# A change to a kernel

A Trainium2 kernel in raw Bass. Each change is traced through the code before it is run; then its result is given, and at the end why.

## The inputs

From the reference program:

~~~python
D_MODEL = 1024
BATCH = 1
SEQ = 1024
DEPTH = 1
N_MEM = 256
A_HEADS = 4
A_HEAD_DIM = 64
A_V_DIM = 2 * A_HEAD_DIM
B_GROUPS = ((128, 1), (512, 4), (2048, 16))
B_HEADS_PER_GROUP = 4
B_HEAD_DIM = 128
C_HEADS = 4
C_HEAD_DIM = 128
N_BRANCHES = 3
BRANCH_WIDTH = 512
D_FF = -(-8 * D_MODEL // (3 * 256)) * 256
Q_BLOCK = 128
EPS = 1e-6
ALIBI_MAX_BIAS = 8.0
A_QK_COLS = A_HEADS * 2 * A_HEAD_DIM
A_V_COLS = A_HEADS * A_V_DIM
B_COLS = len(B_GROUPS) * B_HEADS_PER_GROUP * B_HEAD_DIM
C_Q_COLS = C_HEADS * C_HEAD_DIM
IN_SIZES = (A_QK_COLS, A_QK_COLS, A_V_COLS, B_COLS, B_COLS, B_COLS, C_Q_COLS)
D_IN = sum(IN_SIZES)
DEPTH_2 = 2
MEM_LEN = 256
HEAD_DIM = 64
N_MIX_HEADS = D_MODEL // HEAD_DIM
N_MEM_HEADS = 4
N_TOK_HEADS = N_MIX_HEADS - N_MEM_HEADS
TOK_WIDTH = N_TOK_HEADS * HEAD_DIM
MEM_WIDTH = N_MEM_HEADS * HEAD_DIM
MIX_WIDTH = TOK_WIDTH + MEM_WIDTH
Q_LORA = 384
KV_LORA = 256
QK_NOPE = 64
QK_ROPE = 32
V_DIM = HEAD_DIM
QK_DIM = QK_NOPE + QK_ROPE
CONV_W = 4
def setup_inputs(seed=0):
    out = dict(first_inputs(seed))
    for name, value in second_inputs(seed + 1).items():
        if name != "x":
            out[name + "_2"] = value
    return out
def setup_inputs(seed=0):
    import zlib
    import numpy as np
    out = dict(_drawn_inputs(seed))
    spreads = {}
    factors = {'norm_mix': 3.367,
     'b_gate': 8.0,
     'a_q_norm': 5.952,
     'a_k_norm': 6.366,
     'a_lambda_k1': 8.0,
     'a_lambda_q2': 8.0,
     'a_subln': 6.578,
     'b_q_norm': 8.0,
     'b_k_norm': 8.0,
     'mem_norm': 8.0,
     'c_q_norm': 8.0,
     'c_k_norm': 8.0,
     'norm_ffn': 3.95,
     'mem_2': 3.108,
     'mla_q_norm_2': 8.0,
     'mla_w_uq_2': 2.713,
     'mla_kv_norm_2': 8.0,
     'lru_conv_b_2': 6.271,
     'lru_b_rgate_2': 64.0,
     'lru_b_igate_2': 64.0,
     'w_mem_kv_2': 2.995,
     'ln_g_2': 3.972,
     'ln_b_2': 3.506}
    for name, (base, spread) in spreads.items():
        noise = np.random.default_rng([zlib.crc32(name.encode()), seed]).standard_normal(out[name].shape)
        drawn = base * np.exp(spread * noise) if base else spread * noise
        out[name] = __import__('jax').numpy.asarray(drawn.astype(out[name].dtype))
    for name, factor in factors.items():
        out[name] = (out[name] * factor).astype(out[name].dtype)
    return out
~~~

## The kernel

This version passes the check below. Parts that the changes do not touch are left out, as marked.

~~~python
import math
from contextlib import ExitStack
import numpy as np
import concourse.bass as bass
from concourse import mybir
from concourse.alu_op_type import AluOpType as ALU
F = mybir.dt.float32
R = mybir.dt.float32r
I32 = mybir.dt.int32
ACT = mybir.ActivationFunctionType
AX = mybir.AxisListType
T = 1024
EPS = 1e-6
LAMBDA_INIT = 0.8 - 0.6 * math.exp(-0.3 * 0)
ALPHA = 4.0 ** 0.25
# ... lines 16 to 18 left out
GATE_ORDER = (0, 2, 1)
# ... lines 20 to 22 left out
def weight_plan():
# ... lines 24 to 30 left out
    for part in ("v0", "qk0", "qk1", "qk2", "v2", "qk3"):
# ... lines 32 to 50 left out
    f0 = 0
    for nf in FFN_PARTS:
# ... lines 53 to 95 left out
class Rec:
    pass
class Place:
    def __init__(self, i, ps, use, filled, drained):
        self.i, self.ps = i, ps
        self.full, self.read, self.before = (filled, use), (drained, use), (drained, use - 1)
class Banks:
    def __init__(self, every, ids):
        self.every, self.ids, self.i = every, ids, 0
    def take(self):
        i = self.ids[self.i]
        self.i = (self.i + 1) % len(self.ids)
        ps, filled, drained, used = self.every[i]
        used[0] += 1
        return Place(i, ps, used[0], filled, drained)
class Slots:
    def __init__(self, bufs):
        self.bufs, self.free, self.i = bufs, [[] for _ in bufs], 0
    def take(self):
        i = self.i
        self.i = (i + 1) % len(self.bufs)
        return i, self.bufs[i], flat(self.free[i])
def flat(*signals):
    out = []
    for s in signals:
        if isinstance(s, list):
            out += flat(*s)
        elif s is not None:
            out.append(s)
    return out
class Waits:
    def __init__(self, e, step):
        self.e, self.seen, self.step, self.steps, self.last = e, {}, step, 0, (step, 0)
    def wait_ge(self, sem, value):
        if self.seen.get(sem.name, 0) < value:
            self.seen[sem.name] = value
            self.e.wait_ge(sem, value)
    def wait_each(self, signals):
        for s in signals:
            self.wait_ge(*s)
    def sig(self, signal):
        self.last = signal
        return signal[0]
    def inner(self):
        self.steps += 1
        self.last = (self.step, self.steps)
        return self.step
def build(nc, d):
# ... lines 144 to 149 left out
    with ctx:
        sems, counted = {}, {}
        def semaphore(name):
# ... lines 153 to 155 left out
        def signal(name, by=1):
            counted[name] = counted.get(name, 0) + by
            return (semaphore(name), counted[name])
        work = []
        def emit(kind, r=None):
            work.append((kind, r))
        BASE = 16512
        KB = 1024
# ... lines 164 to 171 left out
        H = SPL + 32 * KB
# ... lines 173 to 177 left out
        hhi = at("hhi", [8, T], R, H)
        hlo = at("hlo", [8, T], R, H + 32 * KB)
        def rest(name, shape, dtype, off):
            n = 4 * int(np.prod(shape))
            assert REST + off + n <= END, (name, REST + off + n - END)
            return at(name, shape, dtype, REST + off)
        every = [(ctx.enter_context(nc.psum_tensor(f"ps{i}", [128, 512], F)), semaphore(f"filled{i}"),
                  semaphore(f"drained{i}"), [0]) for i in range(8)]
        DB_ALL, DB_TWO = Banks(every, (0, 1, 2, 3, 4, 7)), Banks(every, (0, 1))
        DB = DB_ALL
# ... lines 188 to 206 left out
        ws = {"loaded": 0, "split": 0, "used": 0}
# ... lines 208 to 227 left out
        def w_split():
# ... lines 229 to 236 left out
            def part(o):
                r = Rec()
                cut = slice(o, min(o + step, n))
                r.raw, r.hi, r.lo, r.free = raw[b][:, cut], h[:, cut], l[:, cut], free
                r.loaded = (semaphore(f"raw{b}"), 16 * (i // 2 + 1))
                r.hi_done, r.lo_done = signal("w_hi"), signal("w_lo")
                spl_done[i] = r.lo_done
                emit("w_split", r)
                if o + step >= n:
                    raw_free[b] = [r.lo_done]
                    w_load()
# ... lines 248 to 251 left out
        def w_pump(chunk=-1):
            if w_todo and chunk < 0:
                w_todo.pop(0)[1]()
            while w_todo and w_todo[0][0] <= chunk:
                w_todo.pop(0)[1]()
        def open_extra(name, offs, *free):
            extra_bufs[:] = [(rest(f"xhi_{name}{i}", [2048], R, o), rest(f"xlo_{name}{i}", [2048], R, o + 8 * KB))
                             for i, o in enumerate(offs)]
            extra_free[:] = flat(*free)
            w_split()
            w_split()
            w_pump(ws["split"])
        class Chunk:
            def __init__(self):
                self.i = ws["used"]
                ws["used"] += 1
                if self.i == 0:
                    w_split()
                w_pump(self.i)
                self.split = spl_done[self.i]
                self.bufs = bufs_of(self.i)
            def part(self, j):
                o = sum(part_size(p) for p in plan[self.i][:j])
                p = plan[self.i][j]
                n = part_size(p)
                return tuple(w[:, o:o + n].rearrange("p (k c) -> p k c", k=p[2]) for w in self.bufs)
            def done(self, full):
                if self.i in ring:
                    spl_free[ring[self.i]] = [full]
                    w_split()
        pend = []
        def tick():
            for g in list(pend):
                if next(g, 0) == 0:
                    pend.remove(g)
        def views(pair, cut):
            return tuple((lambda k, w=w: w[:, k, cut]) for w in pair)
# ... lines 289 to 297 stand in the diff
            return place.full
        st_n = [0]
        def stat(n):
            if st_n[0] + n > 384:
# ... lines 302 to 324 left out
        def row_T(src, t, ready, dst=None, unmix=False):
# ... lines 326 to 330 left out
            nk = src.shape[-1] // 128
# ... lines 332 to 372 left out
        h_at = {}
# ... lines 374 to 423 left out
        def qk_evac(t, place, dh, outs, done):
# ... lines 425 to 433 left out
            ss = stat(q.nseg)
# ... lines 435 to 552 left out
        def unit(comps, ready, scale, nblk, ew, V, post, finish, btok=None, vready=(), v_at=None):
# ... lines 554 to 618 left out
        DB = DB_TWO
# ... lines 620 to 696 left out
        def projV0(j):
# ... lines 698 to 707 left out
            for s in range(2):
                by_tok = bV0[s][:, :, :].rearrange("p x (s r) -> p r (x s)", r=4)
                for hf in range(2):
# ... lines 711 to 713 left out
                    strip = evac(p, [(by_tok[:, 2 * hf:2 * hf + 2, :], b)], b_free)
# ... lines 715 to 750 left out
        for h in range(4):
            for qt in range(8):
                q, k, tb = aq[h % 2], ak[h % 2], atab[h % 2]
                res, at_ = key_order(qt)
# ... lines 755 to 786 left out
            if i < 24:
                return (0, 0, 9, 2, 2, 2, 2, 1)[i - 16]
            return 0 if i < 25 else 1 if i < 32 else 4
        attA.run(a_units, lag_t=2, lag_v=1, fill=a_fill, fill_n=a_fill_n)
# ... lines 791 to 802 stand in the diff
                def split_out():
                    for c in range(4):
                        r = Rec()
                        r.src, r.hi, r.lo = orw[:, c, :], ohi[:, c, :], olo[:, c, :]
                        r.free = flat(gm["load"], b_read, gm["branch"])
                        r.hi_done, r.lo_done = signal("out_hi"), signal("out_lo")
                        emit("out_split", r)
                    osp[:] = [r.lo_done]
# ... lines 811 to 816 left out
                for dd in range(8):
# ... lines 818 to 821 left out
                    for hf in range(2):
# ... lines 823 to 825 left out
                        mm3(r.gate, r.gate.ps[:, :], views(ch.part(0), slice(0, 128)), views(hpair, r.cut), 8, ch.split)
                        r.si, r.t, r.t_free = scr.take()
                        r.bias = hb_gate[:, g * 8 + dd:g * 8 + dd + 1]
                        emit("gate_tanh", r)
                        gm["gate"] = r.gate.full
                        halves.append(r)
                        yield
# ... lines 833 to 838 stand in the diff
                            gm["branch"] = mm3(r.branch, r.branch.ps[:, :], views(ch.part(1), slice(0, 128)),
                                               views((ohi, olo), r.cut), 4, ch.split, osp)
                            r.mix, r.first, r.mix_free = mix[:, dd_, r.cut], first, flat(b_free) if first else []
# ... lines 842 to 848 stand in the diff
        gate_gen = gates()
        TB = TB_THREE
        attB = Att([x[:, :] for x in bE], [x[:, :] for x in bPT], [x[:, :] for x in bO], SB2, OB)
        for s_ in (attB.E, attB.PT, attB.O):
            s_.free = [list(a_done) for _ in s_.bufs]
# ... lines 854 to 909 left out
        DB = DB_ALL
        drain(gate_gen)
        x1 = rest("x1", [8, T], F, 48 * KB)
        t_x1 = {t: load(f"xb{t}", x1[:, t, :], mixed_rows(d["x"], t), osp, gm["branch"]) for t in range(8)}
        gbf = rest("gbf", [T], F, 0)
# ... lines 915 to 932 stand in the diff
                if j not in got:
# ... lines 934 to 940 stand in the diff
                for j in range(2):
                    chs = chunks[j]
                    for t in range(t0, t0 + 4):
# ... lines 944 to 951 stand in the diff
                        tick()
                    if t0:
                        for ch in chs():
# ... lines 955 to 971 stand in the diff
            r = Rec()
            r.src, r.junk, r.ss, r.n, r.loaded = x1[:, t, :], sqf[:, :], stat(1), T, flat(x1_done[t], osp)
            row_sq(r)
            yield
            r.out, r.gain, r.free = xsf[t % 2][:, :], gbf[:, :], flat(t_gbf, xsf_free[t % 2])
            row_scale(r)
# ... lines 978 to 1031 stand in the diff
            def x2_row(t):
                x2_st[t] = store("x2", mixed_rows(d["x2"], t), x1[:, t, :], x1_done[t])
# ... lines 1034 to 1045 stand in the diff
        kv_tok = [None, None]
        def x2_free():
            return flat(x2_st[7], list(x2_last.values()))
        for l in range(2):
            ch = Chunk()
            for s in range(2):
                p = DB.take()
# ... lines 1053 to 1060 left out
            drain(tok_groups(ch, 0, 2, 8, (m2h, m2l), 256, ev))
# ... lines 1062 to 1098 left out
        for c, n in ((0, 256), (1, 256), (2, 160)):
# ... lines 1100 to 1105 left out
            drain(tok_groups(ch, 0, 8, 8, hpair, n, ev, h_at[7]))
            ch.done(ch.last)
        ch = Chunk()
# ... lines 1109 to 1118 left out
        gT = rest("gT", [8, T], F, 0)
        g_tok = {}
# ... lines 1121 to 1136 left out
        h_free = [m]
        DB = DB_TWO
# ... lines 1139 to 1186 left out
        mem_us = mem_units(kv[0], kv_tok[0], qm_tok)
# ... lines 1188 to 1238 left out
        attN.run(mem_us, lag_t=2, lag_v=2, fill=proj0, fill_n=lambda i: 4 if i == 0 else 0 if i < 32 else 2)
# ... lines 1240 to 1267 left out
        us = [u for pair in pairs for u in pair]
        attM.run(us, lag_t=2, fill=fills_m(), fill_n=1, lag_v=2)
        c_dead = us[-1].v_full
        m_fin = us[-1].fin
        w_eager[0] = False
        DB = DB_ALL
# ... lines 1274 to 1286 stand in the diff
                if j == 0:
                    sums[t] = stat(2)
                r.place, r.o, r.sum, r.before = p, res[:, t, j * 512:(j + 1) * 512], sums[t][:, j:j + 1], t_res[t]
                emit("ln_add", r)
# ... lines 1291 to 1296 stand in the diff
                emit("ln_stats", r)
                yield
                r.done = signal("ln_row")
# ... lines 1300 to 1306 stand in the diff
        ln_tok, h1_st, h1_last = {}, {}, {}
        def h1_row(t, done):
            ln_tok[t] = done
# ... lines 1310 to 1316 stand in the diff
        for hf in range(2):
            cut = slice(hf * 512, hf * 512 + 512)
            for s in range(2):
                p = DB.take()
                mq_last = mm3(p, p.ps[:, :], views(chq.part(0), sl(s * 128, 128)), views(hpair, cut), 8, chq.split,
                              h_at[4 * hf + 3])
                got.append((p, qm[:, s, cut]))
# ... lines 1324 to 1333 left out
        up = rest("up", [1028], F, 32 * KB)
# ... lines 1335 to 1350 left out
        mem_us = mem_units(kv[0], qm_tok, t_kv1b)
        att_steps = attL.steps(mem_us, 2)
        DB = DB_TWO
# ... lines 1354 to 1369 left out
        left = iter(())
        t_pad = t_pad0
        lru_prev = free1
        for s in range(6):
# ... lines 1374 to 1387 left out
            drain(left)
# ... lines 1389 to 1396 left out
            for gi, (dst, bias) in enumerate(((rg, ex), (ig, zq))):
                for hf in range(2):
                    r = Rec()
                    r.cut = slice(hf * 512, hf * 512 + 512)
                    r.place, r.w, r.conv, r.free = DB.take(), lw[:, s, gi, :], L.conv, prev
# ... lines 1402 to 1404 left out
                    m = r.place.full
                if gi == 0:
                    next(att_steps, None)
# ... lines 1408 to 1427 stand in the diff
                                                   ("out", "h1", "x2", "kv1", "outB"))] + t_outC + t_outA
        block = ctx.enter_context(nc.Block())
        @block.sync
        def _(e):
            w = Waits(e, None)
            for kind, r in work:
                if kind == "w_load":
                    w.wait_each(r.raw_free)
                    e.dma_start(raw[r.buf][:, 0:r.n], r.src).then_inc(r.landed[0], 16)
                elif kind in ("load", "store"):
                    w.wait_each(r.after)
                    e.dma_start(r.dst, r.src).then_inc(r.landed[0], 16)
# ... lines 1440 to 1442 left out
        def _(e):
            w = Waits(e, None)
            def mm3_run(r):
# ... lines 1446 to 1452 stand in the diff
                return x
            def turn(place, blocks, rows=128):
                for j, b in enumerate(blocks):
                    x = e.transpose(place.ps[0:rows, j * 128:(j + 1) * 128], b, ident[:, :])
                return x
            for kind, r in work:
                if kind == "mm3":
                    w.wait_ge(*r.place.before)
                    w.wait_ge(*r.split)
                    w.wait_each(r.operands)
# ... lines 1463 to 1465 left out
                elif kind == "row_T":
                    w.wait_ge(*r.place.before)
                    w.wait_ge(*t_ident)
                    w.wait_each(r.ready)
                    turn(r.place, [r.src[:, j * 128:(j + 1) * 128] for j in range(r.nb)]).then_inc(r.place.full[0], 1)
                elif kind == "v_turn":
                    w.wait_ge(*r.place.before)
                    w.wait_ge(*r.strip)
# ... lines 1474 to 1478 left out
                elif kind == "score":
                    w.wait_ge(*r.place.before)
                    w.wait_each(r.u.qk_ready)
                    qs, ks = (r.q, r.rhs) if isinstance(r.q, list) else ([r.q], [r.rhs])
# ... lines 1483 to 1488 left out
                elif kind == "prob":
                    w.wait_ge(*r.place.before)
                    w.wait_each(r.ready)
# ... lines 1492 to 1508 left out
                elif kind == "mq_turn":
                    w.wait_ge(*r.place.before)
                    w.wait_ge(*r.rotated)
                    turn(r.place, r.src, 96).then_inc(r.place.full[0], 1)
# ... lines 1513 to 1518 left out
        def _(e):
            w = Waits(e, semaphore("act_step"))
            for kind, r in work:
                if kind == "w_split":
                    w.wait_ge(*w.last)
                    w.wait_ge(*r.loaded)
                    w.wait_each(r.free)
                    e.activation(r.hi, r.raw, ACT.Copy).then_inc(w.sig(r.hi_done), 1)
                elif kind == "row_sq":
                    w.wait_ge(*w.last)
                    w.wait_each(r.loaded)
                    e.activation(r.junk, r.src, ACT.Square, accum_out=r.ss).then_inc(w.sig(r.summed), 1)
                elif kind == "row_T":
# ... lines 1532 to 1534 left out
                    e.activation(r.hi, pv, ACT.Copy).then_inc(w.sig(r.hi_done), 1)
# ... lines 1536 to 1565 left out
                elif kind == "exp":
                    w.wait_ge(*w.last)
                    w.wait_ge(*r.scored)
                    e.activation(r.e, r.e, ACT.Exp, bias=r.nm, scale=-1.0, accum_out=r.den).then_inc(w.sig(r.done), 1)
# ... lines 1570 to 1575 left out
                elif kind == "post_norm":
# ... lines 1577 to 1579 left out
                    w.wait_ge(*r.mixed)
                    e.activation(r.o, r.v_place.ps[:, 0:128], ACT.Square, scale=r.r0, accum_out=r.ss).then_inc(w.sig(r.summed), 1)
                elif kind == "fin_T":
# ... lines 1583 to 1585 left out
                    if r.og is not None:
                        w.wait_ge(*t_small)
                        e.activation(r.oT, r.f_place.ps[:, 0:128], ACT.Copy, scale=r.og).then_inc(w.sig(r.f_place.read), 1)
                    else:
                        e.activation(r.oT, r.f_place.ps[:, 0:128], ACT.Copy).then_inc(w.sig(r.f_place.read), 1)
                elif kind == "out_split":
                    w.wait_ge(*w.last)
                    w.wait_each(r.free)
                    e.activation(r.hi, r.src, ACT.Copy).then_inc(w.sig(r.hi_done), 1)
                elif kind == "gate_tanh":
                    w.wait_ge(*w.last)
                    w.wait_ge(*r.gate.full)
                    w.wait_each(r.t_free)
                    e.activation(r.t[:, :], r.gate.ps[:, :], ACT.Tanh, scale=0.5, bias=r.bias).then_inc(w.sig(r.gate.read), 1)
                elif kind == "rows_split":
                    w.wait_ge(*w.last)
                    w.wait_each(r.free)
                    e.activation(r.hi, r.src, ACT.Copy, scale=r.scale).then_inc(w.sig(r.hi_done), 1)
                elif kind == "silu":
                    w.wait_ge(*w.last)
                    w.wait_ge(*r.gate.full)
                    w.wait_each(r.t_free)
                    e.activation(r.t[:, :], r.gate.ps[:, :], ACT.Tanh, scale=0.5).then_inc(w.sig(r.tanh), 1)
                    w.wait_ge(*w.last)
                    w.wait_ge(*r.up.read)
                    w.wait_each(r.f_free)
                    e.activation(r.hi, r.t[:, :], ACT.Copy, scale=0.5).then_inc(w.sig(r.hi_done), 1)
                elif kind == "m2_split":
                    w.wait_ge(*w.last)
                    w.wait_ge(*t_m2)
                    e.activation(m2h[:, :, :], m2r[:, :, :], ACT.Copy).then_inc(w.sig(m2_hi), 1)
# ... lines 1617 to 1623 left out
                elif kind == "gate_strip":
# ... lines 1625 to 1627 left out
                    e.activation(r.o, r.place.ps[:, :], ACT.Tanh, scale=0.5).then_inc(w.sig(r.tanh), 1)
# ... lines 1629 to 1640 left out
                elif kind == "ln_stats":
# ... lines 1642 to 1644 left out
                    e.activation(lsq[:, :], r.r, ACT.Square, bias=r.sum0, accum_out=r.ss).then_inc(w.sig(r.summed), 1)
                elif kind == "lru_small":
                    w.wait_ge(*w.last)
                    w.wait_ge(*lz_ab)
                    e.activation(ex, ab, ACT.Exp, scale=-1.0).then_inc(w.sig(lz_ex), 1)
                elif kind == "lru_gate":
# ... lines 1651 to 1654 left out
                    e.activation(r.dst, r.place.ps[:, :], ACT.Tanh, scale=0.5, bias=r.bias).then_inc(w.sig(r.place.read), 1)
                elif kind == "decay_exp":
# ... lines 1657 to 1659 left out
                    e.activation(av[:, :], rg[:, :], ACT.Exp, scale=ab[:, s], bias=ab[:, s]).then_inc(w.sig(r.a_done), 1)
                    w.wait_ge(*w.last)
                    e.activation(tv[:, :], rg[:, :], ACT.Tanh, scale=lm[:, s], bias=lm[:, s]).then_inc(w.sig(r.t_done), 1)
                elif kind == "decay_root":
                    w.wait_ge(*w.last)
                    e.activation(tv[:, :], tv[:, :], ACT.Sqrt, scale=0.25).then_inc(w.sig(r.root), 1)
        @block.vector
        def _(e):
            w = Waits(e, semaphore("dve_step"))
            def inner(make):
                w.wait_ge(*w.last)
                make().then_inc(w.inner(), 1)
            def lo_of(r, src):
                e.tensor_tensor(r.lo, src, r.hi.bitcast(F), ALU.subtract).then_inc(w.sig(r.lo_done), 1)
            def rotate(x1_, x2_, o1, o2, w1_, w2_, done):
# ... lines 1675 to 1678 left out
                e.tensor_tensor(o1, w1_[0], w1_[1], ALU.subtract).then_inc(w.inner(), 1)
# ... lines 1680 to 1703 left out
            def lru_consts():
# ... lines 1705 to 1726 left out
                e.memset(up[:, 0:3], 0.0).then_inc(w.sig(t_pad0), 1)
            for kind, r in work:
                if kind == "w_split":
                    w.wait_ge(*w.last)
                    w.wait_ge(*r.hi_done)
                    lo_of(r, r.raw)
                elif kind == "row_scale":
# ... lines 1734 to 1736 left out
                    e.scalar_tensor_tensor(r.out, r.src, r.ss, r.gain, ALU.mult, ALU.mult).then_inc(w.sig(r.scaled), 1)
                elif kind == "row_T":
                    w.wait_ge(*w.last)
                    w.wait_ge(*r.hi_done)
                    pv = r.place.ps[:, 0:r.nb * 128].rearrange("p (k c) -> p k c", k=r.nb)
                    e.tensor_tensor(r.lo, pv, r.hi.bitcast(F), ALU.subtract).then_inc(w.sig(r.place.read), 1)
# ... lines 1743 to 1761 left out
                elif kind == "qk_sq":
                    w.wait_ge(*w.last)
                    w.wait_ge(*r.squared)
                    e.tensor_reduce(r.ss, r.sq.rearrange("p (s c) -> p s c", c=r.dh), AX.X, ALU.add).then_inc(w.sig(r.summed), 1)
# ... lines 1766 to 1771 left out
                elif kind == "score":
                    u = r.u
                    src, out = r.place.ps[:, 0:r.n], r.out
# ... lines 1775 to 1779 left out
                    else:
                        w.wait_each(u.btok)
                        if isinstance(r.q, list):
                            src, out = [a.rearrange("p (g c) -> p g c", g=len(r.q)) for a in (src, out)]
# ... lines 1784 to 1796 left out
                elif kind == "lam_mix":
# ... lines 1798 to 1800 left out
                    x.then_inc(w.sig(r.mixed), 1)
# ... lines 1802 to 1815 left out
                elif kind == "post_norm":
                    w.wait_ge(*w.last)
                    w.wait_ge(*r.rstd)
                    e.tensor_scalar(r.o, r.v_place.ps[:, 0:128], r.r0, r.ss, ALU.mult, ALU.mult).then_inc(w.sig(r.v_place.read), 1)
                elif kind == "out_split":
                    w.wait_ge(*w.last)
                    w.wait_ge(*r.hi_done)
                    lo_of(r, r.src)
                elif kind == "gate_mix":
                    t, b = r.t[:, :], r.branch.ps[:, :]
                    w.wait_ge(*w.last)
                    w.wait_ge(*r.gate.read)
                    w.wait_ge(*r.branch.full)
                    w.wait_each(r.mix_free)
                    out = r.mix if r.first else t
                    e.scalar_tensor_tensor(out, t, 1.0, b, ALU.add, ALU.mult).then_inc(w.sig(r.branch.read), 1)
                    if not r.first:
# ... lines 1833 to 1847 stand in the diff
                    w.wait_ge(*r.tanh)
                    e.scalar_tensor_tensor(t, t, 1.0, g.ps[:, :], ALU.add, ALU.mult).then_inc(w.sig(g.read), 1)
                    w.wait_ge(*w.last)
                    w.wait_ge(*b.full)
                    e.tensor_tensor(t, t, b.ps[:, :], ALU.mult).then_inc(w.sig(b.read), 1)
                    w.wait_ge(*w.last)
                    w.wait_ge(*r.hi_done)
                    x = e.scalar_tensor_tensor(r.lo, t, 0.5, r.hi.bitcast(F), ALU.mult, ALU.subtract)
                    x.then_inc(w.sig(r.lo_done), 1)
                elif kind == "m2_split":
                    w.wait_ge(*w.last)
                    w.wait_ge(*m2_hi)
                    e.tensor_tensor(m2l[:, :, :], m2r[:, :, :], m2h[:, :, :].bitcast(F), ALU.subtract).then_inc(w.sig(m2_lo), 1)
# ... lines 1861 to 1873 left out
                elif kind == "gate_strip":
                    w.wait_ge(*w.last)
                    w.wait_ge(*r.tanh)
                    e.scalar_tensor_tensor(r.o, r.o, 1.0, r.place.ps[:, :], ALU.add, ALU.mult).then_inc(w.sig(r.place.read), 1)
                elif kind == "fin_mul":
# ... lines 1879 to 1881 left out
                    e.tensor_tensor(r.gate, r.f_place.ps[:, 0:128], r.gate, ALU.mult).then_inc(w.sig(r.f_place.read), 1)
                elif kind == "ln_add":
# ... lines 1884 to 1886 left out
                    x = e.tensor_tensor_reduce(out=r.o, in0=r.place.ps[:, :], in1=r.o, scale=ALPHA, scalar=0.0,
                                               op0=ALU.add, op1=ALU.add, accum_out=r.sum)
                    x.then_inc(w.sig(r.place.read), 1)
                elif kind == "ln_stats":
# ... lines 1891 to 1903 stand in the diff
                    s = r.s
                    w.wait_ge(*w.last)
                    w.wait_ge(*r.up_ready)
                    e.tensor_scalar(xc[:, :], up[:, 0:T], col("conv_w", 4 * s, 1), col("conv_b", s, 1),
# ... lines 1908 to 1920 left out
                elif kind == "lru_scan":
# ... lines 1922 to 1924 left out
                    e.tensor_tensor(gT[:, r.s, :], gg[:, :], hs[:, :], ALU.mult).then_inc(w.sig(r.out), 1)
        @block.gpsimd
        def _(e):
            w = Waits(e, semaphore("pool_step"))
# ... lines 1929 to 1934 stand in the diff
                    w.wait_ge(*r.summed)
                    e.tensor_scalar(r.ss, r.ss, 1.0 / r.ss_n, EPS, ALU.mult, ALU.add).then_inc(w.inner(), 1)
                    w.wait_ge(*w.last)
                    w.wait_ge(*t_hn)
                    e.tensor_tensor(r.ss, r.ss, half_neg[:, 0:n], ALU.pow).then_inc(w.sig(r.rstd), 1)
# ... lines 1940 to 1943 left out
def tables():
# ... lines 1945 to 1950 left out
    for j in range(4):
        row = []
        for g in range(3):
            c = np.arange(B_TAB[g])[None, :]
            if g == 0:
                dd = c - 131 - 4 * p
                ok = np.abs(dd) <= 64
            else:
                sub = c - 128 - p
                dd = 4 * sub
                ok = np.abs(sub) <= 64 if g == 1 else sub % 4 == 0
            row.append(np.where(ok, -sb[g, j] * np.abs(dd) * math.sqrt(128.0), NEG))
        tab_b.append(np.concatenate(row, axis=1))
# ... lines 1964 to 1966 left out
def kernel(**inputs):
# ... lines 1968 to 1980 left out
        for name, r0, nk, cut in parts:
            w = np.concatenate([mats[name][r0:r0 + nk * 128, c:c + n] for c, n in cut], axis=1)
            row.append(w.reshape(nk, 128, -1).transpose(1, 0, 2).reshape(128, -1))
        stream.append(np.concatenate(row, axis=1).reshape(-1))
    rows = lambda v: np.broadcast_to(v.reshape(1, -1), (128, v.size))
# ... lines 1986 to 2023 left out
~~~

## The check

Each version is built for the chip and then run in the instruction-level simulator with its race detector on. The run must end, and the outputs must be finite and agree with the reference within bounds. A version can fail by a data race, a semaphore race, a deadlock, NaN or inf, wrong values, a read of memory that it has not written, or a refusal by the build. The simulator fills memory that was never written with NaN and refuses most reads of bytes that still belong to an earlier tile. The race detector takes semaphore waits and drains, with what follows from them, as order. Queue order serves between TensorE's matmuls and transposes, except in the row-tile case below; on another engine it does not order a compute instruction's write after an earlier compute instruction's read, whatever the distance. It also counts as data races, when nothing orders them, two engines on one PSUM bank and 32-partition quadrant, reads included; two matmuls from different row tiles of one tiling mode into one bank and quadrant; and two Pool instructions in which different Q7 cores both read or both write the same 16 partitions, the cores being counted from each operand's start partition. A wait on an engine's compute instruction covers its earlier compute instructions. Most reads of SBUF or PSUM bytes last written under another tensor's name are refused, padding included.

## Change 1, to the kernel above

~~~diff
--- before.py
+++ after.py
@@ -289,9 +289,10 @@
         hpair = (hhi, hlo)
         def sl(a, n):
             return slice(a, a + n)
-        def mm3(place, out, lhs, rhs, nk, split, *operands, last=True):
+        def mm3(place, out, lhs, rhs, nk, split, *operands, last=True, blocks=None):
             r = Rec()
             r.place, r.out, r.lhs, r.rhs, r.nk, r.last = place, out, lhs, rhs, nk, last
+            r.blocks = blocks or [(k, None) for k in range(nk)]
             r.split, r.operands = split, flat(*operands)
             emit("mm3", r)
             w_pump()
@@ -791,12 +792,27 @@
         drain(a_fill)
         u = a_units[-1]
         a_done = [u.fin, u.v_full, u.exps[-1], u.s_full, t_outA]
+        def split_cut(src, scale, k, cut, by_pool, *free):
+            assert scale == 1.0 or not by_pool
+            r = Rec()
+            r.src, r.hi, r.lo, r.scale = src[:, k, cut], hhi[:, k, cut], hlo[:, k, cut], scale
+            r.free, r.by_pool = flat(*free), by_pool
+            r.hi_done, r.lo_done = signal("rows_hi"), signal("rows_lo_pool" if by_pool else "rows_lo")
+            emit("rows_split", r)
+            return r.lo_done
+        def split_rows(src, scale, ready_of, *free):
+            w_pump(ws["split"])
+            return {t: split_cut(src, scale, slice(0, 8), sl(t * 128, 128), False, ready_of(t), *free) for t in range(8)}
+        def split_halves(src, scale, k, free_of):
+            return [split_cut(src, scale, k, sl(hf * 512, 512), False, free_of(hf)) for hf in range(2)]
+        def split_strip(src, scale, k, by_pool, *free):
+            return [split_cut(src, scale, k, slice(0, T), by_pool, *free)] * 2
         mix = rest("mix", [8, T], F, 16 * KB)
         orw = rest("orw", [4, T], F, 0)
         ohi = rest("ohi", [4, T], R, 48 * KB)
         olo = rest("olo", [4, T], R, 64 * KB)
         scr = Slots([rest(f"scr{i}", [512], F, (80 + 2 * i) * KB + 512) for i in range(4)])
-        mix_tok, gm = {}, {"branch": None}
+        mix_done, mix_rows, gm = {}, {}, {"branch": None}
         def gates():
             for g in GATE_ORDER:
                 first = g == GATE_ORDER[0]
@@ -833,6 +849,11 @@
                     waiting.append((dd, ch, halves))
                     if first and dd == 0:
                         continue
+                    end = g == GATE_ORDER[-1] and dd == 7
+                    if end:
+                        w_pump(ws["split"])
+                        for k in range(7):
+                            mix_rows[k] = split_strip(mix, 1.0, k, k in (2, 4, 6), mix_done[k], gm["gate"])
                     for dd_, ch, halves in waiting:
                         for hf, r in enumerate(halves):
                             r.branch = DB.take()
@@ -842,7 +863,10 @@
                             r.mixed = r.branch.read if first else signal("mix_added")
                             emit("gate_mix", r)
                             scr.free[r.si] = [r.mixed]
-                            mix_tok[hf] = r.mixed
+                            mix_done[dd_] = r.mixed
+                            if end:
+                                mix_rows.setdefault(7, []).append(
+                                    split_cut(mix, 1.0, 7, r.cut, False, r.mixed, gm["gate"]))
                         ch.done(gm["branch"])
                     waiting = []
         osp = []
@@ -915,18 +939,6 @@
         xsf = [rest(f"xsf{i}", [T], F, (4 + 4 * i) * KB) for i in range(2)]
         sqf = rest("sqf", [T], F, 12 * KB)
         t_gbf = load("gbf", gbf[:, :], d["norm_ffn_b"], osp)
-        def split_rows(src, scale, ready_of, *free):
-            out = {}
-            w_pump(ws["split"])
-            for t in range(8):
-                cut = sl(t * 128, 128)
-                r = Rec()
-                r.src, r.hi, r.lo, r.scale = src[:, :, cut], hhi[:, :, cut], hlo[:, :, cut], scale
-                r.free = flat(ready_of(t), *free)
-                r.hi_done, out[t] = signal("rows_hi"), signal("rows_lo")
-                r.lo_done = out[t]
-                emit("rows_split", r)
-            return out
         def four_chunks():
             got = {}
             def pair(j):
@@ -934,7 +946,7 @@
                     got[j] = [Chunk(), Chunk()]
                 return got[j]
             return [lambda: pair(0), lambda: pair(1)]
-        def row_tiles(chunks, per_bank, lhs, nk, ready, add, finish):
+        def row_tiles(chunks, per_bank, lhs, nk, blocks, add, finish):
             w = 512 // per_bank
             w_eager[0] = True
             for t0 in (0, 4):
@@ -944,8 +956,8 @@
                         p = DB.take()
                         cs_ = chs()
                         for x, ch in enumerate(cs_):
-                            m = mm3(p, p.ps[:, w * x:w * x + w], lhs(t), views(ch.part(0), slice(0, w)), nk, ch.split, ready(t),
-                                    last=x == len(cs_) - 1)
+                            m = mm3(p, p.ps[:, w * x:w * x + w], lhs(t), views(ch.part(0), slice(0, w)), nk, ch.split,
+                                    last=x == len(cs_) - 1, blocks=blocks(t))
                         add(t, j, p)
                         if j:
                             pend.append(finish(t))
@@ -955,17 +967,17 @@
                             ch.done(m)
             w_eager[0] = False
             return m
-        def add_rows(name):
+        def add_rows(name, scale):
             def add(t, j, p):
                 r = Rec()
+                r.scale = scale
                 r.place, r.o, r.before = p, x1[:, t, j * 512:(j + 1) * 512], flat(x1_done[t])
                 emit("row_add", r)
                 x1_done[t] = p.read
             return add
-        sp_tok = split_rows(mix, 0.5, lambda t: mix_tok[t // 4], gm["gate"])
         chunks = four_chunks()
         chunks[0]()
-        open_extra("w_out", (16 * KB, 32 * KB), sp_tok[7])
+        open_extra("w_out", (16 * KB, 32 * KB), [rows for k in range(8) for rows in mix_rows[k]])
         x1_done, h_at = dict(t_x1), {}
         xsf_free = [None, None]
         def norm_row(t):
@@ -978,54 +990,75 @@
             yield
             p = row_T(xsf[t % 2][:, :], t, r.scaled)
             h_at[t], xsf_free[t % 2] = p.read, p.full
-        x_last = row_tiles(chunks, 2, lambda t: views(hpair, sl(t * 128, 128)), 8, lambda t: sp_tok[t], add_rows("x1"), norm_row)
+        x_last = row_tiles(chunks, 2, lambda t: views(hpair, sl(t * 128, 128)), 8,
+                           lambda t: [(k, mix_rows[k][t // 4]) for k in range(8)], add_rows("x1", 0.5), norm_row)
         strips = Slots([(rest(f"fhi{i}", [T], R, 8 * i * KB), rest(f"flo{i}", [T], R, (8 * i + 4) * KB)) for i in range(6)])
         for i in range(2, 6):
             strips.free[i] = [x_last]
+        strips.i = 2
+        def f_half(ch, strip, f_free, hf, tokens):
+            fi, (fh, fl) = strip
+            r = Rec()
+            cut = slice(hf * 512, hf * 512 + 512)
+            r.gate = DB.take()
+            mm3(r.gate, r.gate.ps[:, :], views(ch.part(0), slice(0, 128)), views(hpair, cut), 8, ch.split,
+                h_at[4 * hf + 3])
+            tick()
+            r.up = DB.take()
+            m = mm3(r.up, r.up.ps[:, :], views(ch.part(1), slice(0, 128)), views(hpair, cut), 8, ch.split)
+            tick()
+            r.f_free = f_free
+            r.si, r.t, r.t_free = scr.take()
+            r.tanh, r.hi_done, r.lo_done = signal("f_tanh"), signal("f_hi"), signal("f_lo")
+            r.hi, r.lo = fh[:, cut], fl[:, cut]
+            emit("silu", r)
+            scr.free[r.si] = [r.lo_done]
+            tokens.append(r.lo_done)
+            return m
         f0 = 0
         for nf in FFN_PARTS:
             got = []
-            for f in range(nf):
-                ch = Chunk()
-                fi, (fh, fl), f_free = strips.take()
+            if f0 == 0:
+                chs, taken = [Chunk(), Chunk()], [strips.take(), strips.take()]
+                made = [[], []]
                 for hf in range(2):
-                    r = Rec()
-                    cut = slice(hf * 512, hf * 512 + 512)
-                    r.gate = DB.take()
-                    mm3(r.gate, r.gate.ps[:, :], views(ch.part(0), slice(0, 128)), views(hpair, cut), 8, ch.split,
-                        h_at[4 * hf + 3])
-                    tick()
-                    r.up = DB.take()
-                    m2 = mm3(r.up, r.up.ps[:, :], views(ch.part(1), slice(0, 128)), views(hpair, cut), 8, ch.split)
-                    tick()
-                    r.f_free = flat(f_free, h_at[7], xsf_free) if f0 + f < 2 else f_free
-                    r.si, r.t, r.t_free = scr.take()
-                    r.tanh, r.hi_done, r.lo_done = signal("f_tanh"), signal("f_hi"), signal("f_lo")
-                    r.hi, r.lo = fh[:, cut], fl[:, cut]
-                    emit("silu", r)
-                    scr.free[r.si] = [r.lo_done]
-                ch.done(m2)
-                got.append((fi, fh, fl, r.lo_done))
+                    for f in range(2):
+                        m2 = f_half(chs[f], taken[f][0:2], taken[f][2], hf, made[f])
+                        if hf:
+                            chs[f].done(m2)
+                got = [(taken[f][0], *taken[f][1], made[f]) for f in range(2)]
+                for i in range(2):
+                    strips.free[i] = flat(h_at[7], xsf_free)
+            else:
+                for f in range(nf):
+                    ch = Chunk()
+                    fi, pair, f_free = strips.take()
+                    made = []
+                    for hf in range(2):
+                        m2 = f_half(ch, (fi, pair), f_free, hf, made)
+                    ch.done(m2)
+                    got.append((fi, *pair, made))
             last_h = m2
             lhs_h, lhs_l = [g[1] for g in got], [g[2] for g in got]
-            f_ready = r.lo_done
             def rows_of(t):
                 cut, hs_, ls_ = sl(t * 128, 128), lhs_h, lhs_l
                 return (lambda k: hs_[k][:, cut]), (lambda k: ls_[k][:, cut])
+            def strips_of(t):
+                return [(k, g[3][t // 4]) for k, g in enumerate(got)]
             f0 += nf
             if f0 < 22:
-                add = add_rows("ffn")
+                add = add_rows("ffn", 1.0)
                 for c in range(2):
                     ch = Chunk()
                     for t in range(8):
                         p = DB.take()
-                        m = mm3(p, p.ps[:, :], rows_of(t), views(ch.part(0), slice(0, 512)), nf, ch.split, f_ready)
+                        m = mm3(p, p.ps[:, :], rows_of(t), views(ch.part(0), slice(0, 512)), nf, ch.split, blocks=strips_of(t))
                         add(t, c, p)
                     ch.done(m)
                 for g in got:
                     strips.free[g[0]] = [m]
                 if f0 == 18:
-                    m2r = rest("m2r", [8, 256], F, 32 * KB)
+                    m2r = rest("m2r", [8, 256], F, 0)
                     t_m2 = load("mem2", m2r[:, :, :], d["mem2T"], m)
                 continue
             x2_st, x2_last = {}, {}
@@ -1034,12 +1067,12 @@
                 yield
                 p = row_T(x1[:, t, :], t, x1_done[t], unmix=True)
                 h_at[t], x2_last[t] = p.read, p.full
-            m2l = rest("m2l", [8, 256], R, 32 * KB)
-            m2h = rest("m2h", [8, 256], R, 40 * KB)
+            m2l = rest("m2l", [8, 256], R, 0)
+            m2h = rest("m2h", [8, 256], R, 8 * KB)
             m2_hi, m2_lo = signal("m2_hi"), signal("m2_lo")
             emit("m2_split")
             pairs_ = [[Chunk()], [Chunk()]]
-            m = row_tiles([lambda: pairs_[0], lambda: pairs_[1]], 1, rows_of, nf, lambda t: f_ready, add_rows("ffn"), x2_row)
+            m = row_tiles([lambda: pairs_[0], lambda: pairs_[1]], 1, rows_of, nf, strips_of, add_rows("ffn", 1.0), x2_row)
         ffn_done = m
         w_eager[0] = True
         kv = [rest(f"kv{l}", [2, 2, 256], F, (72 + 4 * l) * KB) for l in range(2)]
@@ -1274,13 +1307,14 @@
         lng = rest("lng", [T], F, 64 * KB)
         lnb = rest("lnb", [T], F, 68 * KB)
         lsq = rest("lsq", [T], F, 76 * KB)
-        def out_ln(layer, res, t_res, y_tok, free, after):
+        lcen = rest("lcen", [T], F, 80 * KB)
+        def out_ln(layer, res, t_res, rows, free, after):
             t_g = load(f"lng{layer}", lng[:, :], d["ln_g_b"][layer], free)
             t_b = load(f"lnb{layer}", lnb[:, :], d["ln_b_b"][layer], free)
-            sp_tok = split_rows(gT, 0.5 / ALPHA, lambda t: y_tok, h_free)
+            blocks, split_all = rows()
             chunks = four_chunks()
             chunks[0]()
-            open_extra(f"ln{layer}", (0, 16 * KB), sp_tok[7])
+            open_extra(f"ln{layer}", (0, 16 * KB), split_all)
             sums = {}
             def add(t, j, p):
                 r = Rec()
@@ -1291,6 +1325,7 @@
             def ln_row(t):
                 r = Rec()
                 r.r, r.sum0, r.sum1, r.free = res[:, t, :], sums[t][:, 0:1], sums[t][:, 1:2], flat(free)
+                r.g, r.b = lng[:, :], lnb[:, :]
                 r.mean = signal("ln_mean")
                 r.loaded = [t_g, t_b]
                 rstd(r, stat(1), T, signal("ln_squared"))
@@ -1300,7 +1335,7 @@
                 emit("ln_apply", r)
                 yield
                 after(t, r.done)
-            return row_tiles(chunks, 2, lambda t: views(hpair, sl(t * 128, 128)), 8, lambda t: sp_tok[t], add, ln_row)
+            return row_tiles(chunks, 2, lambda t: views(hpair, sl(t * 128, 128)), 8, blocks, add, ln_row)
         x1b = rest("x1b", [8, T], F, 32 * KB)
         t_rx2 = {t: load(f"x2b{t}", x1b[:, t, :], d["x2"][t * 128:(t + 1) * 128, :], x2_free(), c_dead) for t in range(8)}
         h_free = [us[-1].v_full, us[-1].fin]
@@ -1310,7 +1345,10 @@
             h1_st[t] = store("h1", d["h1"][:, t, :], x1b[:, t, :], done)
             p = row_T(x1b[:, t, :], t, done)
             h_at[t], h1_last[t] = p.read, p.full
-        o2_last = out_ln(0, x1b, t_rx2, m_fin, [c_dead, m_fin], h1_row)
+        def rows0():
+            made = split_rows(gT, 0.5 / ALPHA, lambda t: m_fin, h_free)
+            return (lambda t: [(k, made[t]) for k in range(8)]), made[7]
+        o2_last = out_ln(0, x1b, t_rx2, rows0, [c_dead, m_fin], h1_row)
         chq, chg = Chunk(), Chunk()
         got = []
         y_free = o2_last
@@ -1408,20 +1446,30 @@
             L.ig_done = signal("lru_in")
             emit("lru_in", L)
             left = decay(L)
-        for n in range(4):
-            for _ in range(2):
-                next(att_steps, None)
+        h_free = [m]
+        y_rows = {}
+        def y_split(*ks):
+            for k in ks:
+                y_rows[k] = split_strip(gT, 0.5 / ALPHA, k, False, g_tok[k], h_free)
+        next(left, None)
+        for ks in ((0, 1), (2, 3), (4,)):
+            next(att_steps, None)
+            next(att_steps, None)
             next(left, None)
-        h_free = [m]
-        lru_done = [g_tok[5]]
+            y_split(*ks)
         drain(att_steps)
+        y_rows[5] = split_halves(gT, 0.5 / ALPHA, 5, lambda hf: [g_tok[5], h_free])
         m_fin = [mem_us[-1].fin, g_tok[5]]
-        l_dead = flat(mem_us[-1].v_full, m_fin, mem_us[-1].s_full, lru_done)
+        y_rows[6], y_rows[7] = [split_halves(gT, 0.5 / ALPHA, k, lambda hf: [m_fin, h_free]) for k in (6, 7)]
+        l_dead = flat(mem_us[-1].v_full, m_fin, mem_us[-1].s_full, g_tok[5])
         DB = DB_ALL
         t_rh1 = {t: load(f"h1b{t}", x1b[:, t, :], d["h1"][:, t, :], h1_st[7], l_dead) for t in range(8)}
+        def rows1():
+            w_pump(ws["split"])
+            return (lambda t: [(k, y_rows[k][t // 4]) for k in range(8)]), [x for k in range(8) for x in y_rows[k]]
         def out_row(t, done):
             store("out", d["out"][t * 128:(t + 1) * 128, :], x1b[:, t, :], done)
-        out_ln(1, x1b, t_rh1, m_fin, l_dead, out_row)
+        out_ln(1, x1b, t_rh1, rows1, l_dead, out_row)
         while pend:
             tick()
         out_stores = [counted_to for counted_to in ((sems["st_" + k], counted["st_" + k]) for k in
@@ -1446,7 +1494,9 @@
                 (lh, ll), (rh, rl) = r.lhs, r.rhs
                 n = 3 * r.nk
                 m = 0
-                for k in range(r.nk):
+                for k, made in r.blocks:
+                    if made:
+                        w.wait_ge(*made)
                     for a, b in ((lh(k), rh(k)), (lh(k), rl(k)), (ll(k), rh(k))):
                         x = e.matmul(r.out, a, b, start=(m == 0), stop=(m == n - 1))
                         m += 1
@@ -1833,15 +1883,17 @@
                         w.wait_ge(*w.last)
                         e.tensor_tensor(r.mix, r.mix, t, ALU.add).then_inc(w.sig(r.mixed), 1)
                 elif kind == "rows_split":
-                    w.wait_ge(*w.last)
-                    w.wait_ge(*r.hi_done)
-                    x = e.scalar_tensor_tensor(r.lo, r.src, r.scale, r.hi.bitcast(F), ALU.mult, ALU.subtract)
-                    x.then_inc(w.sig(r.lo_done), 1)
+                    if not r.by_pool:
+                        w.wait_ge(*w.last)
+                        w.wait_ge(*r.hi_done)
+                        x = e.scalar_tensor_tensor(r.lo, r.src, r.scale, r.hi.bitcast(F), ALU.mult, ALU.subtract)
+                        x.then_inc(w.sig(r.lo_done), 1)
                 elif kind == "row_add":
                     w.wait_ge(*w.last)
                     w.wait_ge(*r.place.full)
                     w.wait_each(r.before)
-                    e.tensor_tensor(r.o, r.place.ps[:, :], r.o, ALU.add).then_inc(w.sig(r.place.read), 1)
+                    x = e.scalar_tensor_tensor(r.o, r.place.ps[:, :], r.scale, r.o, ALU.mult, ALU.add)
+                    x.then_inc(w.sig(r.place.read), 1)
                 elif kind == "silu":
                     t, g, b = r.t[:, :], r.gate, r.up
                     w.wait_ge(*w.last)
@@ -1891,13 +1943,13 @@
                     w.wait_ge(*w.last)
                     x = e.tensor_scalar(r.sum0, r.sum0, r.sum1, -1.0 / T, ALU.add, ALU.mult)
                     x.then_inc(w.sig(r.mean), 1)
+                    w.wait_each(r.loaded)
+                    w.wait_each(r.free)
+                    inner(lambda: e.scalar_tensor_tensor(lcen[:, :], r.r, r.sum0, r.g, ALU.add, ALU.mult))
                 elif kind == "ln_apply":
                     w.wait_ge(*r.rstd)
-                    inner(lambda: e.tensor_scalar(r.r, r.r, r.sum0, r.ss, ALU.add, ALU.mult))
-                    w.wait_each(r.loaded)
-                    inner(lambda: e.tensor_tensor(r.r, r.r, lng[:, :], ALU.mult))
-                    w.wait_ge(*w.last)
-                    e.tensor_tensor(r.r, r.r, lnb[:, :], ALU.add).then_inc(w.sig(r.done), 1)
+                    w.wait_ge(*w.last)
+                    e.scalar_tensor_tensor(r.r, lcen[:, :], r.ss, r.b, ALU.mult, ALU.add).then_inc(w.sig(r.done), 1)
                 elif kind == "lru_small":
                     lru_consts()
                 elif kind == "conv":
@@ -1929,6 +1981,10 @@
             for kind, r in work:
                 if kind == "half_neg":
                     e.memset(half_neg, -0.5).then_inc(w.sig(t_hn), 1)
+                elif kind == "rows_split" and r.by_pool:
+                    w.wait_ge(*w.last)
+                    w.wait_ge(*r.hi_done)
+                    e.tensor_tensor(r.lo, r.src, r.hi.bitcast(F), ALU.subtract).then_inc(w.sig(r.lo_done), 1)
                 elif kind in ("row_sq", "qk_sq", "post_norm", "ln_stats"):
                     n = r.ss.shape[-1]
                     w.wait_ge(*w.last)
~~~

### Trace

**Step 1, the hunks in order.**
- `mm3` gains `blocks`, a list of (k, signal).
- `split_cut`, `split_rows`, `split_halves` and `split_strip` write `hhi`/`hlo`; semaphore `rows_lo_pool` is new.
- `gates` keeps `mix_done[dd]` and splits mix strips 0..6 before the last branch, and strip 7 by halves after it.
- `row_tiles` takes `blocks`; `row_add` takes `r.scale`.
- `open_extra("w_out")` waits on all of `mix_rows`.
- FFN: `strips.i = 2`; the first two strips are made half by half; the frees of slots 0 and 1 change; tokens are kept per half.
- m2r/m2l move to 0 and m2h to 8 KB.
- `lcen` is added at 80 KB; `ln_stats` and `ln_apply` are re-cut.
- LRU tail: `y_rows` strips are split early; `rows0` and `rows1` feed `out_ln`.
- PE waits inside the k loop; DVE skips Pool splits; Pool gains a `tensor_tensor`.

**Step 2, mm3 on PE.** `n = 3 * r.nk` sets `stop`, so `blocks` must hold nk entries. The out projection gives 8 entries for nk = 8. A plain call gives `[(k, None) for k in range(nk)]`. FFN gives len(got), which is 2 when `f0 == 0`. Must the first part then be 2? Yes: `for f in range(2)` makes two strips while `nf` sets n. `FFN_PARTS` is left out. The printed code fixes only its partial sums: 18 is tested, and 22 ends it. A first part of 2 fits (2,4,4,4,4,4), but that remains unseen. Signals are tuples, so `if made` is true for a real one and `wait_ge(*made)` unpacks.

**Step 3, the mix splits.** At g = 1 (last of `(0, 2, 1)`), dd = 7, are `mix_done[0..6]` present? `first` is false there, so `waiting` empties at every dd, and dd 0..6 have set them. The value is hf = 1's `mix_added`; hf = 0 precedes it on DVE behind `w.wait_ge(*w.last)`.

ACT overwrites `hhi` with `free` = `mix_done[k]`, `gm["gate"]`. All gate matmuls of dd 7 are already issued, because `waiting.append` follows both halves. The tensor page has matmuls completing in program order, so the last `gate.full` covers every earlier reader of `hpair`.

Strip 7: `mix_rows.setdefault(7, []).append(...)` runs for hf 0, then 1, each after its `gate_mix` and with `r.mixed`. The list indexes correctly by t // 4.

**Step 4, Pool's share.** Strips 2, 4 and 6: Pool waits `r.hi_done`, reads mix and hi, and writes `hlo[:, k, :]`. Does it need `mix_done` and the gate wait? ACT waited for both before raising `hi_done`, so they follow. All operands are in SBUF, as the GPSIMD rule requires, and all start at partition 0, so each core keeps its own 16 partitions. The semaphores have one incrementing engine each: `rows_lo` DVE, `rows_lo_pool` Pool, `rows_hi` ACT in emission order.

A later DVE `row_T` writes the same `hlo` bytes. PE waited on `mix_rows[k]` before the matmuls that precede that transpose, and DVE's wait on `hi_done` follows the transpose, so the order holds. The assert `scale == 1.0 or not by_pool` holds with 1.0.

**Step 5, the scale and the reuse of mix.** mix is now split unscaled. `row_add` computes ps * 0.5 + x1 for "x1" and ps * 1.0 + x1 for "ffn". The value is the same as before. It has one PSUM input, which is legal. Extras at 16 to 48 KB cover mix; their free list flattens all eight strips' lo signals, Pool's included, and each lo follows its hi read.

**Step 6, the first FFN strips.** Slots 2 and 3 (16 to 32 KB) wait `x_last`, which covers the extra weight readers. Does `h_at[7]` exist when hf = 1 first names it? After row_tiles, row 7 has had one step; the two ticks of the first `f_half` give `row_scale`, then `row_T`. It is set before hf = 1, and emitted before its reader. The same ticks finish `xsf_free`.

Slots 0 and 1 lie over gbf, xsf0, xsf1 and sqf; their free list is `h_at[7]` plus both transposes. gbf's last read on DVE precedes `h_at[7]`, and sqf's last write precedes `scaled`. `taken[f][0:2]` is (i, (fh, fl)), which unpacks as `fi, (fh, fl)`. The two chunks held at once need two ready splits. Row_tiles' `done` calls issue w_split for ring members, and `Chunk` pumps to its index; the body of w_split is partly unseen.

**Step 7, slots against m2.** Starting at 2, after 18 takes the index is (2 + 18) mod 6 = 2, so the last four strips use 2..5, which is 16 to 48 KB. m2r/m2l (0 to 8) and m2h (8 to 16) are on slots 0 and 1. The load waits `m`, the last matmul of the part ending at 18, and earlier users precede it on PE. m2l over m2r at equal addresses is the same in-place form, and m2h is written after `t_m2`. gT at 0 comes much later; its visible DVE write consumes PSUM from later matmuls. Other users in 0 to 16 KB between are left out.

**Step 8, lcen.** One buffer serves all rows. Does stats(t) overwrite it before apply(t-1) reads? Each tick walks `pend` oldest first, and at most one row joins per tick. At a middle trip: row t-2 runs `after`, row t-1 emits `ln_apply`, row t emits `ln_stats`. DVE's `inner` waits `w.last`, so the read finishes before the next write.

The first write waits `r.loaded` and `r.free`; sum0 is covered by `w.last` = mean. (r + sum0) * g, then * rstd + b, equals the old formula, since sum0 is minus the mean. apply overwrites `r.r` after ACT's square, through `rstd`. lnb's load was waited for on DVE in stats. At 80 KB, scr is the only visible neighbour (from 80.5 KB, ending at 88.5 KB), and it is an FFN buffer; other tenants are left out.

**Step 9, the LRU tail.** `left` is advanced 1 + 3 = 4 times, the former count, so `g_tok[5]` exists. `drain(left)` in the s = 5 trip settled `g_tok[4]`. Strip writes into `hhi` wait `h_free = [m]`, the last gate matmul of s = 5, which covers earlier PE reads. Could attL use the bytes of hhi? att_steps already runs at `if gi == 0` within the s loop, where visible tenancy keeps hpair for projections, so sharing is unlikely.

Strips 6 and 7 wait `m_fin`, including the last `fin`; strip 5 waits `g_tok[5]`. The extras at 0 to 32 KB over gT wait for all of `y_rows`. In `rows0`, `made[7]` is the last count of one DVE semaphore and covers the others.

**Step 10, deadlock.** Each new wait names a signal emitted earlier in `work`: splits before matmuls, loads before `ln_stats`, `gate_mix` before strip 7. Every engine walks the same list, so no cycle forms.

**Step 11, weighing.** No printed line yields a fault. What remains open is the unseen `FFN_PARTS[0]` and unseen tenants at 80 KB and 0 to 16 KB. The riskiest new access is Pool's write of `hlo` under the gate readers; `w.wait_ge(*r.hi_done)`, behind ACT's wait on `gm["gate"]`, closes it. The forecast is a pass.

Verdict before the run: it passes the check (chance of passing: 80 in 100).

### Result

The version passed the check. It also gave the right result on a Trainium2 chip.

## Why change 1 passed

A near version failed with a data race:

~~~text
RaceCondition: Single-core race (core 0)
WRITE(m2h_168) without proper synchronization with prior op READ(fhi5_164) which is PE instruction #12675, but this WRITE is only synchronized with PE instructions through #12664.
Prior Instruction I-15084 :  PE Matmult out=[dt.float32@ps0_set:[[512, 128], [1, 512]]] in=[dt.float32r@wlo0_56_set+1536:[[2048, 128], [1, 512]], dt.float32r@fhi5_164_set:[[1024, 128], [1, 128]]] start_tensor_calc=False stop_tensor_calc=False tile_size=(128, 128) tile_position=(0, 0) 
[cut]
~~~

From that version to this one:

~~~diff
--- before.py
+++ after.py
@@ -1059,5 +1059,5 @@
                     strips.free[g[0]] = [m]
                 if f0 == 18:
-                    m2r = rest("m2r", [8, 256], F, 32 * KB)
+                    m2r = rest("m2r", [8, 256], F, 0)
                     t_m2 = load("mem2", m2r[:, :, :], d["mem2T"], m)
                 continue
@@ -1068,6 +1068,6 @@
                 p = row_T(x1[:, t, :], t, x1_done[t], unmix=True)
                 h_at[t], x2_last[t] = p.read, p.full
-            m2l = rest("m2l", [8, 256], R, 32 * KB)
-            m2h = rest("m2h", [8, 256], R, 40 * KB)
+            m2l = rest("m2l", [8, 256], R, 0)
+            m2h = rest("m2h", [8, 256], R, 8 * KB)
             m2_hi, m2_lo = signal("m2_hi"), signal("m2_lo")
             emit("m2_split")
~~~

The place most easily broken is the rotation of the FFN strips against the m2 buffers. `strips.i = 2` makes the rotation begin at slot 2. After 18 takes it stands at (2 + 18) mod 6 = 2, so the last four strips take slots 2 to 5, 16 to 48 KB. `emit("m2_split")` comes before the final `row_tiles`, and ACT waits only `w.last` and `t_m2` before writing m2h, so nothing holds that write until the last strips are read.

The lines that keep it right are `m2r = rest("m2r", [8, 256], F, 0)`, `m2l = rest("m2l", [8, 256], R, 0)` and m2h at `8 * KB`. They lie on slots 0 and 1, which the last part does not take, and `load("mem2", ..., m)` waits for every earlier matmul there.

The near version kept m2h at `40 * KB`, exactly slot 5. Its message names that pair: WRITE(m2h_168) against READ(fhi5_164). The distance fits the first row of the final projection: with four strips, the eleventh matmul after #12664 is k = 3 with the lo weights, #12675. That #12664 is the last `up` matmul is likely.

In the kernel before the change the rotation began at 0, so the last four took slots 0 to 3 and 32 to 48 KB was free. The deciding rule is the message's; the Trainium skill's architecture page agrees that engines are ordered only by semaphores.

The trace in hindsight. Step 7 decided it: it computed (2 + 18) mod 6 = 2, put the last four strips at 16 to 48 KB and m2 on slots 0 and 1. Recounted, these agree with the code and with the near version's message. The closing weighing named Pool's write of `hlo` as the riskiest access; the near version's run points instead to the m2 placement that step 7 had closed.

Step 2's doubt about the first FFN part and the doubts about tenants at 80 KB and at 0 to 16 KB rested on left-out lines; the pass settles them for the check. Step 9's "so sharing is unlikely" was a guess about left-out allocations, settled the same way.

To carry over. When a change shifts where a ring of buffers starts, recount which slots the last round takes and compare them in bytes with every fixed-address buffer that was placed on the slots formerly idle at that moment.
